# A change to a kernel

A Trainium2 kernel in raw Bass. Each change is traced through the code before it is run; then its result is given, and at the end why.

## The inputs

From the reference program:

~~~python
D_MODEL = 1024
BATCH = 1
SEQ = 256
DEPTH = 2
HEAD_DIM = 64
ROT_DIM = HEAD_DIM // 4
ROPE_THETA = 500000.0
Q_BLOCK = 128
NEG = -1e30
EPS = 1e-6
NSA_HEADS = 8
NSA_GROUPS = 2
NSA_REP = NSA_HEADS // NSA_GROUPS
CMP_LEN = 32
CMP_STRIDE = 16
CMP_HIDDEN = 256
SEL_LEN = 64
SEL_BLOCKS = 16
WINDOW = 512
DSA_HEADS = 8
IDX_HEADS = 8
IDX_DIM = 64
DSA_TOPK = 256
PEER_HEADS = 8
PEER_QDIM = 256
N_KEYS = 128
N_EXPERTS = N_KEYS * N_KEYS
PEER_HALF_TOPK = 16
PEER_TOPK = 16
PEER_TOKEN_BLOCK = 128
PLE_DIM = 256
MIX_A = NSA_HEADS * HEAD_DIM
MIX_B = DSA_HEADS * HEAD_DIM
IN_SIZES = (
    MIX_A,
    6 * NSA_GROUPS * HEAD_DIM,
    3 * NSA_HEADS,
    MIX_B,
    2 * HEAD_DIM,
    IDX_HEADS * IDX_DIM,
    IDX_DIM,
    IDX_HEADS,
    2 * D_MODEL,
)
IN_COLS = sum(IN_SIZES)
kernel_name = 'hybrid_nsa_dsa_peer_ple'
_drawn_inputs = setup_inputs
def setup_inputs(seed: int = 0) -> dict:
    key = jax.random.key(seed)
    ks = jax.random.split(key, 24)
    f32 = jnp.float32
    L = DEPTH
    def nrm(k, shape, scale):
        return jax.random.normal(k, shape, f32) * scale
    def gain(k, shape):
        return 1.0 + 0.05 * jax.random.normal(k, shape, f32)
    offset = jax.random.randint(ks[2], (BATCH, 1), 0, 1024, dtype=jnp.int32)
    positions = offset + jnp.arange(SEQ, dtype=jnp.int32)[None, :]
    return {
        'x': nrm(ks[0], (BATCH, SEQ, D_MODEL), 1.0),
        'p': nrm(ks[1], (DEPTH, BATCH, SEQ, PLE_DIM), 1.0),
        'positions': positions,
        'attn_norm': gain(ks[3], (L, D_MODEL)),
        'w_in': nrm(ks[4], (L, D_MODEL, IN_COLS), D_MODEL ** -0.5),
        'nsa_qk_gain': gain(ks[5], (L, 4, HEAD_DIM)),
        'cmp_pos': nrm(ks[6], (L, 2, CMP_LEN, HEAD_DIM), 0.1),
        'cmp_w1': nrm(ks[7], (L, 2, CMP_LEN * HEAD_DIM, CMP_HIDDEN), (CMP_LEN * HEAD_DIM) ** -0.5),
        'cmp_w2': nrm(ks[8], (L, 2, CMP_HIDDEN, HEAD_DIM), CMP_HIDDEN ** -0.5),
        'dsa_qk_gain': gain(ks[9], (L, 2, HEAD_DIM)),
        'w_branch_a': nrm(ks[10], (L, MIX_A, D_MODEL), MIX_A ** -0.5),
        'w_branch_b': nrm(ks[11], (L, MIX_B, D_MODEL), MIX_B ** -0.5),
        'w_out': nrm(ks[12], (L, D_MODEL, D_MODEL), 0.5 * D_MODEL ** -0.5),
        'ffn_norm': gain(ks[13], (L, D_MODEL)),
        'peer_wq': nrm(ks[14], (L, D_MODEL, PEER_HEADS * PEER_QDIM), D_MODEL ** -0.5),
        'peer_sub_keys': nrm(ks[15], (L, 2, N_KEYS, PEER_QDIM // 2), (PEER_QDIM // 2) ** -0.5),
        'peer_u': nrm(ks[16], (L, N_EXPERTS, D_MODEL), D_MODEL ** -0.5),
        'peer_v': nrm(ks[17], (L, N_EXPERTS, D_MODEL), PEER_HEADS ** -0.5),
        'ple_w': nrm(ks[18], (L, PLE_DIM, D_MODEL), PLE_DIM ** -0.5),
        'ple_gate_w': nrm(ks[19], (L, D_MODEL, D_MODEL), D_MODEL ** -0.5),
        'ple_norm': gain(ks[20], (L, D_MODEL)),
    }
def setup_inputs(seed=0):
    import zlib
    import numpy as np
    out = dict(_drawn_inputs(seed))
    spreads = {}
    factors = {'nsa_qk_gain': 3.166, 'dsa_qk_gain': 2.887}
    for name, (base, spread) in spreads.items():
        noise = np.random.default_rng([zlib.crc32(name.encode()), seed]).standard_normal(out[name].shape)
        drawn = base * np.exp(spread * noise) if base else spread * noise
        out[name] = jnp.asarray(drawn.astype(out[name].dtype))
    for name, factor in factors.items():
        out[name] = (out[name] * factor).astype(out[name].dtype)
    return out
~~~

## The kernel

This version passes the check below. Parts that the changes do not touch are left out, as marked.

~~~python
from contextlib import ExitStack
import concourse.bass as bass
from concourse import mybir
F32 = mybir.dt.float32
F32R = mybir.dt.float32r
BF16 = mybir.dt.bfloat16
I32 = mybir.dt.int32
U32 = mybir.dt.uint32
ALU = mybir.AluOpType
ACT = mybir.ActivationFunctionType
AX = mybir.AxisListType
P = 128
DEPTH, SEQ, D = 2, 256, 1024
NT = SEQ // P
NK = D // P
HD = 64
HEADS = 8
ROT2 = HD // 8
EPS = 1e-6
NEG = -1e30
GONE = -3e38
SCALE = HD ** -0.5
CMP_STRIDE, CMP_LEN, NCMP = 16, 32, 15
CP = 16
TOPK_ROUNDS = 64 // 8
PICKS = 16
NKEYS = 128
PLE = 256
C_NQ, C_KS, C_KW, C_DQ, C_KB, C_IQ, C_IK = 0, 512, 640, 768, 1280, 1344, 1856
C_VS, C_VW, C_CK, C_CV, C_VB, C_NG, C_IW = 1920, 2048, 2176, 2304, 2432, 2496, 2520
ROW = 2528
ROPE_SLOTS, NORM_SLOTS = 30, 21
ROW_BLOCKS = [(b * 512, min(512, ROW - b * 512)) for b in range((ROW + 511) // 512)]
BLK = 1024
B_ROW = 0
B_GATE = B_ROW + 4 * len(ROW_BLOCKS)
B_W1 = B_GATE + 16
B_BR = B_W1 + 8
B_OUT = B_BR + 8
B_WQ = B_OUT + 8
B_EXP = B_WQ + 16
NCHUNK = 128
B_PLEW = B_EXP + 2 * NCHUNK
B_PLEG = B_PLEW + 2
RING = 2
PAIRS = -(-(B_PLEG + 8) // 2)
PAIRS += -PAIRS % RING
ACT_HOTS = (1, 1)
BODY = 2
Q_GA, Q_GF, Q_GAIN, Q_CGAIN = 0, 8, 16, 16 + NORM_SLOTS * HD
Q_POS = Q_CGAIN + HD
Q_W2 = Q_POS + 32
Q_SUB = Q_W2 + 4 * HD
Q_END = Q_SUB + 2 * NKEYS
Q_PT = Q_END
Q_PLEN = Q_PT + 2 * SEQ
NPARAM = Q_PLEN + D
T_NQ, T_DQ, T_IQ, T_KS, T_KW, T_KB, T_IK = 0, 4, 8, 12, 14, 16, 17
T_SRC = [c + 128 * j for c in (C_NQ, C_DQ, C_IQ) for j in range(4)]
ITEMS = [(b, t, hf) for b in range(3) for t in range(NT) for hf in range(2)]
def build(nc, x_in, stream, params, positions, inv_freq, out):
    ctx = ExitStack()
    with ctx:
        def sb(name, shape, dt=F32):
            return ctx.enter_context(nc.sbuf_tensor(name, shape, dt))
        layer_sems = []
        def sem(name, cleared=True):
            s = ctx.enter_context(nc.semaphore(name))
            if cleared:
                layer_sems.append(s)
            return s
        ps = ctx.enter_context(nc.psum_tensor("ps", [P, 8, 512], F32))
        x = sb("x", [P, NT, D])
        hT = sb("hT", [P, NK, SEQ])
        hs = sb("hs", [P, 2, NK * SEQ], F32R)
        split = sb("split", [P, 2, 2, 2, BLK], F32R)
# ... lines 77 to 92 left out
        rest = hT[:, :, :].rearrange("p k t -> p (k t)")
# ... lines 94 to 97 left out
        G = big[:, :].rearrange("p (t i) -> p t i", t=SEQ)
        used = [0]
        def carve(n, *dims, **kw):
            a = big[:, used[0]:used[0] + n]
            used[0] += n
            assert used[0] <= SEQ * NKEYS
            return a.rearrange(*dims, **kw) if dims else a
# ... lines 105 to 110 left out
        Z = carve(2 * 16 * 2 * CP, "p (v j g n) -> p v j g n", v=2, j=16, g=2)
# ... lines 112 to 132 left out
        yT = carve(2 * 4 * SEQ, "p (m k t) -> p m k t", m=2, k=4)
# ... lines 134 to 146 left out
        which = carve(2 * NT * 128, "p (v t h k) -> p v t h k", v=2, t=NT, h=HEADS)
# ... lines 148 to 179 left out
        def bank(b, lo=0, hi=512):
            return ps[:, b, lo:hi]
# ... lines 182 to 187 left out
        pair_free = sem("pair_free", False)
# ... lines 189 to 231 left out
        yT_ready = sem("yT_ready")
# ... lines 233 to 248 left out
        hs_hi = sem("hs_hi")
        hs_lo = sem("hs_lo")
        w_hi = sem("w_hi")
        w_used = sem("w_used")
# ... lines 253 to 262 left out
        pg_ps = sem("pg_ps")
        pg_ready = sem("pg_ready")
        ENGINES = 4
        block = ctx.enter_context(nc.Block())
        @block.sync
        def _(sp):
# ... lines 269 to 273 left out
            with sp.Fori(1, DEPTH * PAIRS // RING) as turn:
                for s in range(RING):
                    need = sp.snap(turn * RING + (s + 1 - RING))
                    src = sp.snap(turn * RING + s)
                    sp.wait_ge(pair_free, need)
                    sp.dma_start(ring[:, s, :, :],
                                 stream[bass.ds(src, 1)].rearrange("o p b c -> p (o b) c")).then_inc(pair_full[s], 16)
            sp.wait_ge(layer_go, DEPTH)
            sp.dma_start(out.rearrange("o (t p) d -> p (o t) d", p=P), x[:, :, :]).then_inc(out_dma, 16)
            sp.wait_ge(out_dma, 16)
        @block.gpsimd
        def _(g):
# ... lines 286 to 307 left out
            with g.Fori(0, DEPTH) as layer:
# ... lines 309 to 323 left out
                g.drain().then_inc(layer_done, 1)
                g.wait_ge(layer_done, layer * ENGINES + ENGINES)
                g.sem_inc(layer_over, 1)
                for s in layer_sems:
# ... lines 328 to 330 left out
        def _(a):
# ... lines 332 to 336 left out
            def norm_squares():
                for t in range(NT):
                    a.activation(junk, x[:, t, :], ACT.Square, accum_out=ss[:, t:t + 1])
                    a.drain()
                a.drain().then_inc(squares, 1)
            def norm_hT(m, b0, gain):
                for j in range(4):
                    a.wait_ge(xT_ps, 4 * m + j + 1)
                    for k in (2 * j, 2 * j + 1):
                        src = bank(b0 + j, (k % 2) * SEQ, (k % 2 + 1) * SEQ)
                        ins = a.activation(hT[:, k, :], src, ACT.Copy,
                                           scale=1.0 if gain is None else par[:, gain + k:gain + k + 1])
                    ins.then_inc(hT_ready, 1)
                    if gain is not None:
                        a.drain()
                        a.activation(hs[:, 0, 2 * j * SEQ:(2 * j + 2) * SEQ], rest[:, 2 * j * SEQ:(2 * j + 2) * SEQ],
                                     ACT.Copy).then_inc(hs_hi, 1)
            with a.Fori(0, DEPTH) as layer:
                mine = params[bass.ds(layer, 1)].rearrange("o p c -> p (o c)")
                a.dma_start(par, mine[:, 0:Q_END]).then_inc(params_in, 16)
                a.dma_start(pT[:, :], mine[:, Q_PT:Q_PLEN]).then_inc(params_in, 16)
                norm_squares()
                turns = PAIRS // RING * 16
                def round_pair(p):
                    a.wait_ge(pair_full[p % RING], layer * turns + 16 * (p // RING + 1))
                    if p >= 2:
                        a.wait_ge(w_used, p - 1)
                    for blk in range(2):
                        a.activation(split[:, p % 2, blk, 0, :], ring[:, p % RING, blk, :], ACT.Copy).then_inc(w_hi, 1)
                round_pair(0)
                round_pair(1)
                a.wait_ge(params_in, 32)
                norm_hT(0, 4, Q_GA)
                for cb, (c0, w) in enumerate(ROW_BLOCKS):
                    round_pair(2 * cb + 2)
                    for t in range(NT):
                        n = cb * NT + t
                        a.wait_ge(row_ps, n + 1)
                        a.activation(rows[:, t, c0:c0 + w], bank(n % 4, 0, w), ACT.Copy).then_inc(row_ready, 1)
                    round_pair(2 * cb + 3)
                a.drain()
# ... lines 378 to 391 left out
                for n in range(9):
                    if n == 4:
                        a.wait_ge(cmp_ps, 3)
                        a.activation(hidT[:, :, :], bank(0, 256, 320).rearrange("p (f c) -> p f c", f=2),
                                     ACT.Copy).then_inc(hid_ready, 1)
                    a.wait_ge(qk_ps, n + 1)
                    a.activation(qkT[:, 2 * n:2 * n + 2, :], bank(4 + n % 4).rearrange("p (s t) -> p s t", s=2),
                                 ACT.Copy).then_inc(qk_ready, 1)
                for t in range(NT):
                    keys = (t + 1) * P
# ... lines 402 to 420 left out
                def exps(i):
                    _, t, _ = ITEMS[i]
                    a.wait_ge(sm_ready, i + 1)
                    if i >= 2:
                        a.wait_ge(pT_ps, i - 1)
                    for h in range(4):
                        ins = a.activation(prob[:, i % 2, h, 0:(t + 1) * P], sm[:, i % 2, h, 0:(t + 1) * P], ACT.Exp,
                                           scale=SCALE, bias=nmax[:, i, h:h + 1], accum_out=sums[:, i, h:h + 1])
                    a.drain().then_inc(prob_ready, 1)
                def copies(i):
                    _, t, _ = ITEMS[i]
                    a.wait_ge(pT_ps, i + 1)
                    if i >= 2:
                        a.wait_ge(o_ps, i - 1)
                    for b in range(t + 1):
                        ins = a.activation(probT[:, i % 2, b, :], bank(4 + b), ACT.Copy)
                    ins.then_inc(pT_ready, 1)
                for i in range(len(ITEMS)):
                    exps(i)
                    if i == 0:
                        a.wait_ge(pcT_ps, 1)
                        a.activation(relu[:, 0:1, :], bank(6, 0, 256).rearrange("p (h s) -> p h s", h=1),
                                     ACT.Copy).then_inc(pcT_ready, 1)
                    if i:
                        copies(i - 1)
                copies(len(ITEMS) - 1)
                for n in range(4):
                    a.wait_ge(yT_ps, n + 1)
                    a.activation(yT[:, n // 2, 2 * (n % 2):2 * (n % 2) + 2, :],
                                 bank(n).rearrange("p (k t) -> p k t", k=2), ACT.Copy).then_inc(yT_ready, 1)
                a.wait_ge(xn_ready, 2)
                norm_squares()
                norm_hT(1, 4, Q_GF)
                def key_copies(h):
                    for t in range(NT):
                        a.wait_ge(ks_ps, h * NT + t + 1)
                        a.activation(keyscore[:, t, 2 * h:2 * h + 2, :],
                                     bank(2 + t, 0, 2 * P).rearrange("p (c n) -> p c n", c=2), ACT.Copy).then_inc(ks_ready, 1)
                for n in range(HEADS):
                    a.wait_ge(q_ps, n + 1)
                    a.activation(qPT[:, 2 * n:2 * n + 2, :], bank(n % 2).rearrange("p (c t) -> p c t", c=2),
                                 ACT.Copy).then_inc(q_ready, 1)
                    if n:
                        key_copies(n - 1)
                key_copies(HEADS - 1)
                first_pair = B_EXP // 2
                def round_block(slot, blk):
                    a.activation(split[:, slot, blk, 0, :], ring[:, slot, blk, :], ACT.Copy).then_inc(hi_ready, 1)
                def gelu(j, acts, weights):
                    a.wait_ge(act_ps, acts)
                    a.wait_ge(wgt_ready, weights)
                    a.activation(act[:, j % 2, :], bank(4 + j % 2, 0, SEQ), ACT.Gelu_apprx_tanh).then_inc(act_ready, 1)
                for p, blks in ((first_pair, (0, 1)), (first_pair + 1, (0,))):
                    a.wait_ge(pair_full[p % RING], layer * turns + 16 * (p // RING + 1))
                    for blk in blks:
                        round_block(p % RING, blk)
                a.wait_ge(gexp_in, 1)
                a.activation(expo[:, :, :, :], expo[:, :, :, :], ACT.Exp).then_inc(gexp_out, 1)
                a.wait_ge(pickT_ps, 1)
                a.activation(pickT[:, 0:2, :], bank(6).rearrange("p (v t) -> p v t", v=2), ACT.Copy).then_inc(pickT_ready, 1)
                a.activation(neg2[:, :], bank(6, SEQ, 2 * SEQ), ACT.Copy, scale=-1.0)
                a.activation(pickT[:, 2, :], bank(7, 0, SEQ), ACT.Copy).then_inc(pickT_ready, 1)
                a.drain()
                a.sem_inc(g_ready, 2)
                def hots(b, step, token):
                    a.wait_ge(g_ps, step + 1)
                    for j in range(4 - ACT_HOTS[b], 4):
                        a.activation(onehot2[:, b, j, :], iota[:, :], ACT.Abs, bias=neg2[:, token(j)])
                    a.drain()
                    for j in range(4 - ACT_HOTS[b], 4):
                        ins = a.activation(onehot2[:, b, j, :], onehot2[:, b, j, :], ACT.Relu, scale=-2.0,
                                           bias=pickT[:, 2, token(j)])
                    ins.then_inc(act_hot_ready, 1)
                def table(b, step, at):
                    a.wait_ge(g_ps, step + 3)
                    a.activation(big[:, at], bank(6 + b), ACT.Copy).then_inc(g_ready, 1)
                hots(0, 0, lambda j: slice(j, j + 1))
                with a.Fori(0, SEQ // 8 - 1) as i:
# ... lines 499 to 507 left out
                with a.Fori(0, NCHUNK // BODY - 1) as i:
                    for j in range(BODY):
                        gelu(j, i * BODY + (j + 1), i * BODY + (j + 1))
                        round_block((first_pair + 1 + j) % RING, 1)
                        slot, step = (first_pair + 2 + j) % RING, (first_pair + 2 + j) // RING
                        a.wait_ge(pair_full[slot], layer * turns + (i * 16 + 16 * (step + 1)))
                        a.wait_ge(wgt_used, i * BODY + (j + 3))
                        round_block(slot, 0)
# ... lines 516 to 520 left out
                for n in range(4):
                    a.activation(pw[:, n // 2, (n % 2) * 512:(n % 2) * 512 + 512], bank(4 + n), ACT.Copy)
                a.drain()
                for t in range(NT):
                    a.activation(junk, pw[:, t, :], ACT.Square, accum_out=psq[:, t:t + 1])
                    a.drain()
                a.drain().then_inc(pw_ready, 1)
                a.wait_ge(xn_ready, 4)
                norm_squares()
                norm_hT(2, 0, None)
                a.wait_ge(pg_ps, 1)
                for n in range(4):
                    a.activation(gate[:, n // 2, (n % 2) * 512:(n % 2) * 512 + 512], bank(4 + n),
                                 ACT.Sigmoid).then_inc(pg_ready, 1)
                a.drain().then_inc(layer_done, 1)
                a.wait_ge(layer_go, layer + 1)
        @block.vector
        def _(v):
# ... lines 539 to 567 left out
            v.wait_ge(consts_pool, 1)
            def rsqrt_mean(step, src, n, meanwhile=()):
                v.tensor_scalar(rms_steps[step], src, 1.0 / n, EPS, ALU.mult, ALU.add).then_inc(rms_in, 1)
                for p in meanwhile:
                    rest_of_pair(p)
                v.wait_ge(rms_out, step + 1)
            def norm_x(m):
                v.wait_ge(squares, m + 1)
                rsqrt_mean((0, 3, 5)[m], ss[:, :], D)
                for t in range(NT):
                    ins = v.tensor_scalar(xn[:, t, :], x[:, t, :], rstd[:, t:t + 1], None, ALU.mult)
                ins.then_inc(xn_ready, 1)
            def rope(lo, hi, c, s, shape):
# ... lines 581 to 591 left out
                v.tensor_tensor(parts[1], hi, s, ALU.mult)
                v.tensor_tensor(parts[2], hi, c, ALU.mult)
                v.tensor_tensor(parts[3], lo, s, ALU.mult)
                v.drain()
                v.tensor_tensor(lo, parts[0], parts[1], ALU.subtract)
                return v.tensor_tensor(hi, parts[2], parts[3], ALU.add)
            def rest_of_hT(m):
                for j in range(4):
                    part = slice(2 * j * SEQ, (2 * j + 2) * SEQ)
                    v.wait_ge(hs_hi, 4 * m + j + 1)
                    v.tensor_tensor(hs[:, 1, part], rest[:, part], hs[:, 0, part].bitcast(F32),
                                    ALU.subtract).then_inc(hs_lo, 1)
            def rest_of(slot, block):
                return v.tensor_tensor(split[:, slot, block, 1, :], ring[:, slot, block, :],
                                       split[:, slot, block, 0, :].bitcast(F32), ALU.subtract)
            def rest_of_pair(p):
                for blk in range(2):
                    v.wait_ge(w_hi, 2 * p + blk + 1)
                    ins = rest_of(p % RING, blk)
                ins.then_inc(pair_free, 1)
            with v.Fori(0, DEPTH) as layer:
                norm_x(0)
                rest_of_pair(0)
                rest_of_hT(0)
                for p in range(1, B_GATE // 2 + 2):
                    rest_of_pair(p)
                v.wait_ge(row_ready, 2 * len(ROW_BLOCKS))
                v.wait_ge(params_in, 32)
# ... lines 620 to 705 left out
                def topk_round():
                    for t in range(NT):
                        v.max(top8[:, t, :], score[:, t, 0:(t + 1) * P])
                    v.drain()
                    for t in range(NT):
                        v.match_replace(score[:, t, 0:(t + 1) * P], top8[:, t, :], score[:, t, 0:(t + 1) * P], GONE)
                    v.drain()
                def dsa_mask():
                    for t in range(NT):
                        keys = (t + 1) * P
                        v.tensor_scalar(dmask[:, t, 0:keys], score[:, t, 0:keys], 0.5 * GONE, NEG, ALU.is_gt, ALU.mult)
                    v.drain()
                    for t in range(NT):
                        keys = (t + 1) * P
                        v.tensor_tensor(dmask[:, t, 0:keys], dmask[:, t, 0:keys], causal[:, SEQ - keys:SEQ], ALU.add)
                    v.drain()
# ... lines 722 to 745 left out
                def weighted(i):
                    b, t, hf = ITEMS[i]
                    v.wait_ge(prob_ready, i + 1)
                    v.reciprocal(coef[:, i, :], sums[:, i, :])
                    v.drain()
                    if b < 2:
                        v.tensor_tensor(coef[:, i, :], coef[:, i, :],
                                        sg[:, t, 8 * (b + 1) + 4 * hf:8 * (b + 1) + 4 * hf + 4], ALU.mult)
                        v.drain()
                    v.wait_ge(o_ps, i + 1)
                    cf = coef[:, i, :].unsqueeze(2).broadcast_to([P, 4, HD])
                    src = bank(6 + i % 2, 0, 256).rearrange("p (h d) -> p h d", h=4)
                    if b == 2:
                        v.tensor_tensor(y[:, 1, t, 256 * hf:256 * hf + 256].rearrange("p (h d) -> p h d", h=4),
                                        src, cf, ALU.mult)
                    else:
                        v.tensor_tensor(o_tmp[:, 0:256].rearrange("p (h d) -> p h d", h=4), src, cf, ALU.mult)
                        v.drain()
                        v.tensor_tensor(y[:, 0, t, 256 * hf:256 * hf + 256], y[:, 0, t, 256 * hf:256 * hf + 256],
                                        o_tmp[:, 0:256], ALU.add)
                    v.drain().then_inc(y_added, 1)
# ... lines 767 to 781 left out
                def compressed_out():
                    for t in range(NT):
                        v.wait_ge(oc_ps, t + 1)
                        v.tensor_tensor(y[:, 0, t, :].rearrange("p (h d) -> p h d", h=HEADS),
                                        bank(4 + t).rearrange("p (h d) -> p h d", h=HEADS),
                                        ccoef[:, t, :].unsqueeze(2).broadcast_to([P, HEADS, HD]), ALU.mult)
                    v.drain().then_inc(y_added, 1)
# ... lines 789 to 794 left out
                    if i == 1:
                        compressed_out()
                    if i >= 2:
                        weighted(i - 2)
                    if i < TOPK_ROUNDS:
                        topk_round()
                weighted(len(ITEMS) - 2)
                weighted(len(ITEMS) - 1)
                v.wait_ge(mg_ready, 8)
                for m in range(NK):
                    v.wait_ge(br_ps, m + 1)
                    v.tensor_tensor(gate_prod[:, 0:SEQ], bank(4 + m % 4, 0, SEQ), gateT[:, m, :], ALU.mult)
                    v.tensor_tensor(gate_prod[:, SEQ:2 * SEQ], bank(4 + m % 4, SEQ, 2 * SEQ), gateT[:, NK + m, :], ALU.mult)
                    v.drain()
                    v.tensor_tensor(mergedT[:, m, :], gate_prod[:, 0:SEQ], gate_prod[:, SEQ:2 * SEQ],
                                    ALU.add)
                    v.drain().then_inc(br_ready, 1)
                v.wait_ge(wo_ps, 1)
                for n in range(4):
                    xs = x[:, n // 2, (n % 2) * 512:(n % 2) * 512 + 512]
                    v.tensor_tensor(xs, bank(n), xs, ALU.add)
                v.drain().then_inc(xn_ready, 1)
                norm_x(1)
                rest_of_hT(1)
                first_pair = B_EXP // 2
                for first, last in ((0, 1), (1, 2), (2, 4), (4, 6), (6, 8)):
                    v.wait_ge(ks_ready, NT * last)
                    both = [(t, c) for t in range(NT) for c in range(2 * first, 2 * last)]
                    heads = [(t, h) for t in range(NT) for h in range(first, last)]
                    hs_ = slice(first, last)
# ... lines 825 to 908 left out
                def weights(j, chunk, acts, used):
                    v.wait_ge(act_ready, acts)
                    v.tensor_tensor(act[:, j % 2, :], act[:, j % 2, :], G[:, :, chunk].squeeze(2), ALU.mult)
                    v.drain()
                    v.wait_ge(wgt_used, used)
                    v.tensor_copy(wgt[:, j % 2, 0, :], act[:, j % 2, :])
                    v.drain()
                    v.tensor_tensor(wgt[:, j % 2, 1, :], act[:, j % 2, :], wgt[:, j % 2, 0, :].bitcast(F32),
                                    ALU.subtract).then_inc(wgt_ready, 1)
                with v.Fori(0, NCHUNK // BODY - 1) as i:
                    for j in range(BODY):
                        weights(j, bass.ds(i * BODY + j, 1), i * BODY + (j + 1), i * BODY + (j + 2))
                        v.wait_ge(hi_ready, i * (2 * BODY) + (2 * j + 4))
                        rest_of((first_pair + 1 + j) % RING, 1).then_inc(pair_free, 1)
                        v.wait_ge(hi_ready, i * (2 * BODY) + (2 * j + 5))
                        rest_of((first_pair + 2 + j) % RING, 0).then_inc(lo_ready, 1)
                weights(0, bass.ds(NCHUNK - 2, 1), NCHUNK - 1, NCHUNK)
                v.wait_ge(hi_ready, 2 * NCHUNK)
                rest_of((first_pair + NCHUNK - 1) % RING, 1).then_inc(pair_free, 1)
                weights(1, bass.ds(NCHUNK - 1, 1), NCHUNK, NCHUNK + 1)
                v.wait_ge(wgt_used, NCHUNK + 3)
                for n in range(4):
                    xs = x[:, n // 2, (n % 2) * 512:(n % 2) * 512 + 512]
                    v.tensor_tensor(xs, bank(n), xs, ALU.add)
                v.drain().then_inc(xn_ready, 1)
                v.wait_ge(pw_ready, 1)
                rsqrt_mean(4, psq[:, :], D)
                norm_x(2)
                v.wait_ge(plen_in, 16)
                for t in range(NT):
                    v.scalar_tensor_tensor(pw[:, t, :], pw[:, t, :], prstd[:, t:t + 1], plen,
                                           ALU.mult, ALU.mult)
                v.drain()
                v.wait_ge(pg_ready, 4)
                for t in range(NT):
# ... lines 944 to 947 left out
                v.drain().then_inc(layer_done, 1)
                v.wait_ge(layer_go, layer + 1)
        @block.tensor
        def _(pe):
            pe.wait_ge(consts_pool, 1)
            pe.wait_ge(consts_dve, 1)
            with pe.Fori(0, DEPTH) as layer:
                turns = PAIRS // RING * 16
                def block_of(n):
                    return ring[:, (n // 2) % RING, n % 2, :]
                def arrive(n):
                    if n % 2 == 0:
                        p = n // 2
                        pe.wait_ge(pair_full[p % RING], layer * turns + 16 * (p // RING + 1))
                owed = [0]
                split_read = [0]
                def settle(ins):
                    if owed[0]:
                        ins.then_inc(pair_free, owed[0])
                        owed[0] = 0
                    elif split_read[0]:
                        ins.then_inc(w_used, split_read[0])
                        split_read[0] = 0
                def norm_T(m, b0):
                    pe.wait_ge(xn_ready, [1, 3, 5][m])
                    for j in range(4):
                        for k in (2 * j, 2 * j + 1):
                            for t in range(NT):
                                ins = pe.transpose(bank(b0 + j, (k % 2) * SEQ + t * P, (k % 2) * SEQ + t * P + P),
                                                   xn[:, t, k * P:(k + 1) * P], ident[:, :])
                                settle(ins)
                        ins.then_inc(xT_ps, 1)
                    pe.wait_ge(hT_ready, 4 * (m + 1))
                PASSES = ((0, 0), (0, 1), (1, 0))
                def columns(out, slot, block):
                    for k in range(NK):
                        for n, (s_, m) in enumerate(PASSES):
                            ins = pe.matmul(out, split[:, slot, block, s_, k * P:(k + 1) * P],
                                            hs[:, m, k * SEQ:(k + 1) * SEQ], start=(k == 0 and n == 0),
                                            stop=(k == NK - 1 and n == 2))
                            settle(ins)
                    return ins
                norm_T(0, 4)
                pe.wait_ge(hs_lo, 4)
                for cb, (c0, w) in enumerate(ROW_BLOCKS):
                    for half in range(2):
                        pe.wait_ge(pair_free, layer * PAIRS + (2 * cb + half + 1))
                        for t in range(NT):
                            n = cb * NT + t
# ... lines 997 to 1009 left out
                def raw_T():
                    pe.wait_ge(cdup_ready, 1)
                    for kv in range(2):
                        for gr in range(2):
                            for t in range(NT):
                                ins = pe.transpose(bank(kv, gr * SEQ + t * P, gr * SEQ + t * P + P),
                                                   cdup[:, t, 2 * kv + gr, :], ident[:, :])
                                settle(ins)
                    ins.then_inc(cmp_ps, 1)
                for c in range(16):
# ... lines 1020 to 1022 left out
                    if c % 2 == 0:
                        pe.wait_ge(pair_free, layer * PAIRS + (blk // 2 + 1))
                    if c % 2 == 0 and c >= 4:
                        pe.wait_ge(mg_ready, c // 2 - 1)
# ... lines 1027 to 1030 left out
                def transposes(n):
                    if n >= 4:
                        pe.wait_ge(qk_ready, n - 3)
                    for s in (2 * n, 2 * n + 1):
                        for t in range(NT):
                            src = rows[:, t, T_SRC[s]:T_SRC[s] + P] if s < T_KS else kdup[:, t, s - T_KS, :]
                            ins = pe.transpose(bank(4 + n % 4, (s % 2) * SEQ + t * P, (s % 2) * SEQ + t * P + P),
                                               src, ident[:, :])
                            settle(ins)
                    ins.then_inc(qk_ps, 1)
                def hidden(kv, b):
                    for j in range(16):
                        if j % 4 == 0:
                            arrive(B_W1 + 4 * kv + j // 4)
                        ins = pe.matmul(ps[0:2 * CP, b, 0:256], Z[:, kv, j, :, :].rearrange("p g n -> p (g n)"),
                                        block_of(B_W1 + 4 * kv + j // 4).rearrange("p (j c) -> p j c", j=4)[:, j % 4, :],
                                        start=(j == 0), stop=(j == 15))
                        settle(ins)
                        if j == 7:
                            ins.then_inc(pair_free, 1)
                    owed[0] += 1
                    ins.then_inc(cmp_ps, 1)
                def hidden_T(kv, b):
                    pe.wait_ge(hid_ready, 2 * kv + 1)
                    for half in range(2):
                        ins = pe.transpose(bank(b, 256 + 32 * half, 288 + 32 * half),
                                           hrow[0:2 * CP, kv, half * P:(half + 1) * P], ident[0:2 * CP, 0:2 * CP])
                        settle(ins)
                    ins.then_inc(cmp_ps, 1)
# ... lines 1060 to 1073 left out
                def side(h):
                    return (h % 2) * HD
# ... lines 1076 to 1113 left out
                def prob_T(i):
                    _, t, _ = ITEMS[i]
                    pe.wait_ge(prob_ready, i + 1)
                    if i == 0:
                        pe.wait_ge(y_added, 1)
                    if i >= 1:
                        pe.wait_ge(pT_ready, i)
                    for b in range(t + 1):
                        for j in range(4):
                            ins = pe.transpose(bank(4 + b, j * P, (j + 1) * P), prob[:, i % 2, j, b * P:(b + 1) * P],
                                               ident[:, :])
                    ins.then_inc(pT_ps, 1)
                def outputs(i):
                    b, t, hf = ITEMS[i]
                    pe.wait_ge(pT_ready, i + 1)
                    if i >= 2:
                        pe.wait_ge(y_added, i)
                    for j in range(4):
                        col = (C_VS + (4 * hf + j) // 4 * HD, C_VW + (4 * hf + j) // 4 * HD, C_VB)[b]
                        for kb in range(t + 1):
                            ins = pe.matmul(bank(6 + i % 2, j * HD, (j + 1) * HD),
                                            probT[:, i % 2, kb, j * P:(j + 1) * P], rows[:, kb, col:col + HD],
                                            start=(kb == 0), stop=(kb == t))
                    ins.then_inc(o_ps, 1)
# ... lines 1138 to 1160 left out
                    m = n // 2
                    for k in (2 * (n % 2), 2 * (n % 2) + 1):
                        for t in range(NT):
                            ins = pe.transpose(bank(n, (k % 2) * SEQ + t * P, (k % 2) * SEQ + t * P + P),
                                               y[:, m, t, k * P:(k + 1) * P], ident[:, :])
                    ins.then_inc(yT_ps, 1)
                pe.wait_ge(yT_ready, 4)
                for m in range(NK):
                    if m >= 4:
                        pe.wait_ge(br_ready, m - 3)
                    for br in range(2):
                        blk = B_BR + 2 * (m // 2) + br
                        if m % 2 == 0:
                            arrive(blk)
                        wv = block_of(blk).rearrange("p (k c) -> p k c", k=4)
                        for k in range(4):
                            ins = pe.matmul(bank(4 + m % 4, br * SEQ, (br + 1) * SEQ),
                                            wv[:, k, (m % 2) * P:(m % 2 + 1) * P], yT[:, br, k, :],
                                            start=(k == 0), stop=(k == 3))
                            settle(ins)
                    ins.then_inc(br_ps, 1)
                    owed[0] += m % 2
                def streamed(blk, b0, left, nk):
                    for k in range(nk):
                        arrive(blk + k)
                        for n in range(4):
                            t = n // 2
                            ins = pe.matmul(bank(b0 + n), left[:, k, t * P:(t + 1) * P],
                                            block_of(blk + k)[:, (n % 2) * 512:(n % 2) * 512 + 512],
                                            start=(k == 0), stop=(k == nk - 1))
                            settle(ins)
                        if k % 2 and k < nk - 1:
                            ins.then_inc(pair_free, 1)
                    owed[0] += 1
                    return ins
                pe.wait_ge(br_ready, NK)
                streamed(B_OUT, 0, mergedT, NK).then_inc(wo_ps, 1)
                norm_T(1, 4)
                sub = par[:, Q_SUB:Q_SUB + 2 * NKEYS].rearrange("p (s n) -> p s n", s=2)
                def key_scores(h):
                    pe.wait_ge(q_ready, h + 1)
                    for t in range(NT):
                        if h:
                            pe.wait_ge(ks_ready, (h - 1) * NT + t + 1)
                        for s in range(2):
                            ins = pe.matmul(bank(2 + t, s * P, (s + 1) * P), qPT[:, 2 * h + s, t * P:(t + 1) * P],
                                            sub[:, s, :], start=True, stop=True)
                            settle(ins)
                        ins.then_inc(ks_ps, 1)
# ... lines 1210 to 1226 left out
                for n in range(4):
                    ins = pe.matmul(bank(n), zero16[:, 0:P], zero16[:, :], start=True, stop=False,
                                    skip_group_check=True)
                    settle(ins)
                first_pair = B_EXP // 2
                def pre_act(b, slot, block):
                    return columns(bank(4 + b, 0, SEQ), slot, block)
                pe.sem_inc(wgt_used, 3)
                pe.wait_ge(hs_lo, 8)
                pe.wait_ge(pair_free, layer * PAIRS + (first_pair + 1))
                for c in range(2):
                    pre_act(c, first_pair % RING, c).then_inc(act_ps, 1)
                pe.wait_ge(picks_ready, 1)
                for w in range(3):
                    for t in range(NT):
# ... lines 1242 to 1255 left out
                def product(b, slot, block, last=False):
                    for n in range(4):
                        t = n // 2
                        for s_, m in PASSES:
                            ins = pe.matmul(bank(n), wgt[:, b, s_, t * P:(t + 1) * P],
                                            split[:, slot, block, m, (n % 2) * 512:(n % 2) * 512 + 512],
                                            start=False, stop=last and s_ == 1, skip_group_check=True)
                    return ins
                def chunk(i, j):
                    slot = (first_pair + 1 + j) % RING
                    pe.wait_ge(lo_ready, i * BODY + (j + 1))
                    pe.wait_ge(wgt_ready, i * BODY + (j + 3))
                    product(j % 2, slot, 0).then_inc(wgt_used, 1)
                    pe.wait_ge(pair_free, layer * PAIRS + (i * BODY + (first_pair + j + 2)))
                    return slot
                with pe.Fori(0, NCHUNK // BODY - 1) as i:
# ... lines 1272 to 1275 left out
                product(0, (first_pair + NCHUNK - 1) % RING, 0).then_inc(wgt_used, 1)
                pe.wait_ge(pair_free, layer * PAIRS + (first_pair + NCHUNK))
                pe.wait_ge(wgt_ready, NCHUNK + 2)
                product(1, (first_pair + NCHUNK - 1) % RING, 1, True).then_inc(wgt_used, 1)
                streamed(B_PLEW, 4, pT[:, :].rearrange("p (k t) -> p k t", k=2), 2).then_inc(pw_ps, 1)
                norm_T(2, 0)
                pe.wait_ge(pw_ready, 1)
                streamed(B_PLEG, 4, hT, NK).then_inc(pg_ps, 1)
                for p in range((B_PLEG + 8) // 2, PAIRS):
                    pe.wait_ge(pair_full[p % RING], layer * turns + 16 * (p // RING + 1))
                    owed[0] += 1
                pe.drain().then_inc(pair_free, owed[0])
                pe.drain().then_inc(layer_done, 1)
                pe.wait_ge(layer_go, layer + 1)
def _stream(i):
    import numpy as np
    blocks = np.zeros((DEPTH, PAIRS * 2, P, BLK), np.float32)
    w_in = i["w_in"]
    cuts = [(0, 512), (512 + 256, 512 + 384), (512 + 512, 512 + 640), (1304, 1816), (1816, 1880), (1944, 2456),
            (2456, 2520), (512 + 384, 512 + 512), (512 + 640, 512 + 768), (512, 640), (640, 768), (1880, 1944),
            (1280, 1304), (2520, 2528)]
    for l in range(DEPTH):
        b = blocks[l]
        rows = np.concatenate([w_in[l][:, lo:hi] for lo, hi in cuts], axis=1).reshape(4, 2, P, ROW)
        for cb, (c0, w) in enumerate(ROW_BLOCKS):
            v = b[B_ROW + 4 * cb:B_ROW + 4 * cb + 4].reshape(4, P, 2, 512)
            v[:, :, :, :w] = rows[:, :, :, c0:c0 + w].transpose(0, 2, 1, 3)
        def columns(w):
            return w.reshape(NK, P, -1, P).transpose(2, 1, 0, 3).reshape(-1, P, BLK)
        b[B_GATE:B_GATE + 16] = columns(w_in[l][:, 2528:])
        for v in range(2):
            b[B_W1 + 4 * v:B_W1 + 4 * v + 4] = i["cmp_w1"][l][v].reshape(4, 4, P, 256).transpose(0, 2, 1, 3).reshape(4, P, BLK)
        for m, name in enumerate(("w_branch_a", "w_branch_b")):
            b[B_BR + m:B_BR + 8:2] = i[name][l].reshape(4, P, 4, 256).transpose(2, 1, 0, 3).reshape(4, P, BLK)
        b[B_OUT:B_OUT + 8] = i["w_out"][l].reshape(8, P, D)
        b[B_WQ:B_WQ + 16] = columns(i["peer_wq"][l])
        u = i["peer_u"][l].reshape(NCHUNK, P, NK, P).transpose(0, 3, 2, 1).reshape(NCHUNK, P, BLK)
        v = i["peer_v"][l].reshape(NCHUNK, P, D)
        e = b[B_EXP:B_EXP + 2 * NCHUNK]
        e[0:2] = u[0:2]
        e[2:254:2], e[3:254:2] = v[0:126], u[2:128]
        e[254:256] = v[126:128]
        b[B_PLEW:B_PLEW + 2] = i["ple_w"][l].reshape(2, P, D)
        b[B_PLEG:B_PLEG + 8] = i["ple_gate_w"][l].reshape(8, P, D)
    return np.ascontiguousarray(blocks.reshape(DEPTH * PAIRS, 2, P, BLK).transpose(0, 2, 1, 3))
# ... lines 1321 to 1337 left out
def kernel(**inputs):
# ... lines 1339 to 1356 left out
    args = [nc.dram_tensor(n, a.shape, mybir.dt.from_np(a.dtype), kind="ExternalInput").ap() for n, a in arrays.items()]
    o = nc.dram_tensor("out_0", (1, SEQ, D), F32, kind="ExternalOutput").ap()
# ... lines 1359 to 1362 left out
~~~

## The check

Each version is built for the chip and then run in the instruction-level simulator with its race detector on. The run must end, and the outputs must be finite and agree with the reference within bounds. A version can fail by a data race, a semaphore race, a deadlock, NaN or inf, wrong values, a read of memory that it has not written, or a refusal by the build. The simulator fills memory that was never written with NaN and refuses most reads of bytes that still belong to an earlier tile.

## Change 1, to the kernel above

~~~diff
--- before.py
+++ after.py
@@ -43,6 +43,7 @@
 B_PLEW = B_EXP + 2 * NCHUNK
 B_PLEG = B_PLEW + 2
 RING = 2
+SPLIT_PAIRS = [*range(B_W1 // 2), *range(B_BR // 2, B_OUT // 2), *range(B_PLEG // 2, B_PLEG // 2 + 4)]
 PAIRS = -(-(B_PLEG + 8) // 2)
 PAIRS += -PAIRS % RING
 ACT_HOTS = (1, 1)
@@ -347,10 +348,9 @@
                         ins = a.activation(hT[:, k, :], src, ACT.Copy,
                                            scale=1.0 if gain is None else par[:, gain + k:gain + k + 1])
                     ins.then_inc(hT_ready, 1)
-                    if gain is not None:
-                        a.drain()
-                        a.activation(hs[:, 0, 2 * j * SEQ:(2 * j + 2) * SEQ], rest[:, 2 * j * SEQ:(2 * j + 2) * SEQ],
-                                     ACT.Copy).then_inc(hs_hi, 1)
+                    a.drain()
+                    a.activation(hs[:, 0, 2 * j * SEQ:(2 * j + 2) * SEQ], rest[:, 2 * j * SEQ:(2 * j + 2) * SEQ],
+                                 ACT.Copy).then_inc(hs_hi, 1)
             with a.Fori(0, DEPTH) as layer:
                 mine = params[bass.ds(layer, 1)].rearrange("o p c -> p (o c)")
                 a.dma_start(par, mine[:, 0:Q_END]).then_inc(params_in, 16)
@@ -359,8 +359,9 @@
                 turns = PAIRS // RING * 16
                 def round_pair(p):
                     a.wait_ge(pair_full[p % RING], layer * turns + 16 * (p // RING + 1))
-                    if p >= 2:
-                        a.wait_ge(w_used, p - 1)
+                    q = SPLIT_PAIRS.index(p)
+                    if q >= 2:
+                        a.wait_ge(w_used, q - 1)
                     for blk in range(2):
                         a.activation(split[:, p % 2, blk, 0, :], ring[:, p % RING, blk, :], ACT.Copy).then_inc(w_hi, 1)
                 round_pair(0)
@@ -443,11 +444,19 @@
                                      ACT.Copy).then_inc(pcT_ready, 1)
                     if i:
                         copies(i - 1)
+                    if i in (6, 8):
+                        round_pair(B_BR // 2 + (i - 6) // 2)
                 copies(len(ITEMS) - 1)
                 for n in range(4):
                     a.wait_ge(yT_ps, n + 1)
                     a.activation(yT[:, n // 2, 2 * (n % 2):2 * (n % 2) + 2, :],
                                  bank(n).rearrange("p (k t) -> p k t", k=2), ACT.Copy).then_inc(yT_ready, 1)
+                    a.drain()
+                    a.activation(hs[:, 0, 2 * n * SEQ:(2 * n + 2) * SEQ],
+                                 yT[:, n // 2, 2 * (n % 2):2 * (n % 2) + 2, :].rearrange("p k t -> p (k t)"),
+                                 ACT.Copy).then_inc(hs_hi, 1)
+                for p in range(B_BR // 2 + 2, B_OUT // 2):
+                    round_pair(p)
                 a.wait_ge(xn_ready, 2)
                 norm_squares()
                 norm_hT(1, 4, Q_GF)
@@ -527,7 +536,10 @@
                 a.drain().then_inc(pw_ready, 1)
                 a.wait_ge(xn_ready, 4)
                 norm_squares()
+                round_pair(B_PLEG // 2)
                 norm_hT(2, 0, None)
+                for p in range(B_PLEG // 2 + 1, B_PLEG // 2 + 4):
+                    round_pair(p)
                 a.wait_ge(pg_ps, 1)
                 for n in range(4):
                     a.activation(gate[:, n // 2, (n % 2) * 512:(n % 2) * 512 + 512], bank(4 + n),
@@ -595,18 +607,18 @@
                 v.drain()
                 v.tensor_tensor(lo, parts[0], parts[1], ALU.subtract)
                 return v.tensor_tensor(hi, parts[2], parts[3], ALU.add)
-            def rest_of_hT(m):
+            def rest_of_hT(m, src=rest):
                 for j in range(4):
                     part = slice(2 * j * SEQ, (2 * j + 2) * SEQ)
                     v.wait_ge(hs_hi, 4 * m + j + 1)
-                    v.tensor_tensor(hs[:, 1, part], rest[:, part], hs[:, 0, part].bitcast(F32),
+                    v.tensor_tensor(hs[:, 1, part], src[:, part], hs[:, 0, part].bitcast(F32),
                                     ALU.subtract).then_inc(hs_lo, 1)
             def rest_of(slot, block):
                 return v.tensor_tensor(split[:, slot, block, 1, :], ring[:, slot, block, :],
                                        split[:, slot, block, 0, :].bitcast(F32), ALU.subtract)
             def rest_of_pair(p):
                 for blk in range(2):
-                    v.wait_ge(w_hi, 2 * p + blk + 1)
+                    v.wait_ge(w_hi, 2 * SPLIT_PAIRS.index(p) + blk + 1)
                     ins = rest_of(p % RING, blk)
                 ins.then_inc(pair_free, 1)
             with v.Fori(0, DEPTH) as layer:
@@ -798,8 +810,11 @@
                         weighted(i - 2)
                     if i < TOPK_ROUNDS:
                         topk_round()
+                    if i in (8, 10):
+                        rest_of_pair(B_BR // 2 + (i - 8) // 2)
                 weighted(len(ITEMS) - 2)
                 weighted(len(ITEMS) - 1)
+                rest_of_hT(1, yT.rearrange("p m k t -> p (m k t)"))
                 v.wait_ge(mg_ready, 8)
                 for m in range(NK):
                     v.wait_ge(br_ps, m + 1)
@@ -809,13 +824,15 @@
                     v.tensor_tensor(mergedT[:, m, :], gate_prod[:, 0:SEQ], gate_prod[:, SEQ:2 * SEQ],
                                     ALU.add)
                     v.drain().then_inc(br_ready, 1)
+                    if m in (1, 3):
+                        rest_of_pair(B_BR // 2 + 2 + m // 2)
                 v.wait_ge(wo_ps, 1)
                 for n in range(4):
                     xs = x[:, n // 2, (n % 2) * 512:(n % 2) * 512 + 512]
                     v.tensor_tensor(xs, bank(n), xs, ALU.add)
                 v.drain().then_inc(xn_ready, 1)
                 norm_x(1)
-                rest_of_hT(1)
+                rest_of_hT(2)
                 first_pair = B_EXP // 2
                 for first, last in ((0, 1), (1, 2), (2, 4), (4, 6), (6, 8)):
                     v.wait_ge(ks_ready, NT * last)
@@ -934,6 +951,10 @@
                 v.wait_ge(pw_ready, 1)
                 rsqrt_mean(4, psq[:, :], D)
                 norm_x(2)
+                rest_of_pair(B_PLEG // 2)
+                rest_of_hT(3)
+                for p in range(B_PLEG // 2 + 1, B_PLEG // 2 + 4):
+                    rest_of_pair(p)
                 v.wait_ge(plen_in, 16)
                 for t in range(NT):
                     v.scalar_tensor_tensor(pw[:, t, :], pw[:, t, :], prstd[:, t:t + 1], plen,
@@ -1164,22 +1185,24 @@
                             ins = pe.transpose(bank(n, (k % 2) * SEQ + t * P, (k % 2) * SEQ + t * P + P),
                                                y[:, m, t, k * P:(k + 1) * P], ident[:, :])
                     ins.then_inc(yT_ps, 1)
-                pe.wait_ge(yT_ready, 4)
+                pe.wait_ge(hs_lo, 8)
                 for m in range(NK):
                     if m >= 4:
                         pe.wait_ge(br_ready, m - 3)
                     for br in range(2):
                         blk = B_BR + 2 * (m // 2) + br
-                        if m % 2 == 0:
-                            arrive(blk)
-                        wv = block_of(blk).rearrange("p (k c) -> p k c", k=4)
+                        if m % 2 == 0 and br == 0:
+                            pe.wait_ge(pair_free, layer * PAIRS + (blk // 2 + 1))
                         for k in range(4):
-                            ins = pe.matmul(bank(4 + m % 4, br * SEQ, (br + 1) * SEQ),
-                                            wv[:, k, (m % 2) * P:(m % 2 + 1) * P], yT[:, br, k, :],
-                                            start=(k == 0), stop=(k == 3))
-                            settle(ins)
+                            for q, (s_, p_) in enumerate(PASSES):
+                                at = k * 256 + (m % 2) * P
+                                ins = pe.matmul(bank(4 + m % 4, br * SEQ, (br + 1) * SEQ),
+                                                split[:, blk // 2 % 2, br, s_, at:at + P],
+                                                hs[:, p_, (4 * br + k) * SEQ:(4 * br + k + 1) * SEQ],
+                                                start=(k == 0 and q == 0), stop=(k == 3 and q == 2))
+                                settle(ins)
                     ins.then_inc(br_ps, 1)
-                    owed[0] += m % 2
+                    split_read[0] += m % 2
                 def streamed(blk, b0, left, nk):
                     for k in range(nk):
                         arrive(blk + k)
@@ -1192,6 +1215,20 @@
                         if k % 2 and k < nk - 1:
                             ins.then_inc(pair_free, 1)
                     owed[0] += 1
+                    return ins
+                def streamed_parts(blk, b0, left):
+                    for k in range(NK):
+                        if k % 2 == 0:
+                            pe.wait_ge(pair_free, layer * PAIRS + ((blk + k) // 2 + 1))
+                        for n in range(4):
+                            t = n // 2
+                            for q, (s_, m) in enumerate(PASSES):
+                                at = k * SEQ + t * P
+                                ins = pe.matmul(bank(b0 + n), left[:, s_, at:at + P],
+                                                split[:, (blk + k) // 2 % 2, k % 2, m, (n % 2) * 512:(n % 2) * 512 + 512],
+                                                start=(k == 0 and q == 0), stop=(k == NK - 1 and q == 2))
+                                settle(ins)
+                        split_read[0] += k % 2
                     return ins
                 pe.wait_ge(br_ready, NK)
                 streamed(B_OUT, 0, mergedT, NK).then_inc(wo_ps, 1)
@@ -1232,7 +1269,7 @@
                 def pre_act(b, slot, block):
                     return columns(bank(4 + b, 0, SEQ), slot, block)
                 pe.sem_inc(wgt_used, 3)
-                pe.wait_ge(hs_lo, 8)
+                pe.wait_ge(hs_lo, 12)
                 pe.wait_ge(pair_free, layer * PAIRS + (first_pair + 1))
                 for c in range(2):
                     pre_act(c, first_pair % RING, c).then_inc(act_ps, 1)
@@ -1280,7 +1317,8 @@
                 streamed(B_PLEW, 4, pT[:, :].rearrange("p (k t) -> p k t", k=2), 2).then_inc(pw_ps, 1)
                 norm_T(2, 0)
                 pe.wait_ge(pw_ready, 1)
-                streamed(B_PLEG, 4, hT, NK).then_inc(pg_ps, 1)
+                pe.wait_ge(hs_lo, 16)
+                streamed_parts(B_PLEG, 4, hs).then_inc(pg_ps, 1)
                 for p in range((B_PLEG + 8) // 2, PAIRS):
                     pe.wait_ge(pair_full[p % RING], layer * turns + 16 * (p // RING + 1))
                     owed[0] += 1
~~~

### Trace

1. Hunks in order.
 - `SPLIT_PAIRS`: the pairs whose weights are split.
 - `norm_hT`: the hs high copy is now unconditional (`hs_hi`).
 - `round_pair`: the `w_used` wait goes by list index.
 - ACT attention loop: pairs of B_BR rounded at i = 6, 8; yT copied to hs[:,0]; the remaining B_BR pairs rounded.
 - ACT end of layer: four B_PLEG pairs rounded.
 - V: `rest_of_hT(m, src)`, `w_hi` index; new `rest_of_pair` calls at i = 8, 10, at m = 1, 3, and at the layer end; `rest_of_hT` renumbered.
 - PE: branch matmuls read split and hs; `streamed_parts` is new; `hs_lo` waits become 8, 12, 16.

2. Constants. There are 5 row blocks, so B_GATE=20, B_W1=36, B_BR=44, B_OUT=52, B_WQ=60, B_EXP=76, B_PLEW=332, B_PLEG=334. The blocks end at 342, giving 171 pairs, padded to PAIRS=172. SPLIT_PAIRS is 0..17, 22..25, 167..170, with indices 0..17, 18..21, 22..25. Plain pairs are 18..21, 26..37, 166 and 171; the experts own 38..165.

3. hs counts. `hs_hi` reaches 4, 8 (yT), 12, 16. V waits `4 * m + j + 1` with m = 0, 1, 2, 3, and `hs_lo` reaches the same totals. PE waits 4, 8, 12, 16. For yT, n covers flat k indices 2n and 2n+1, since 4*(n//2)+2*(n%2)=2n; PE reads `(4 * br + k) * SEQ`. These agree. `a.drain()` stands between the yT write and its re-read, which the Trainium skill's vector engine page calls for in spirit (a same-engine read after write needs ordering; its ScalarE accumulator case is measured stale).

4. Is hs overwritten while PE still reads it? The first ACT write follows `yT_ps`, issued after the row and gate matmuls; matmuls complete in program order (Trainium skill, tensor engine page). The second follows `xT_ps` of norm_T(1), after the branches. The third follows norm_T(2), after the experts. Closed.

5. `w_used` and `w_hi`. Eighteen early releases, if the partly hidden gate loop still gives them, let index 18 wait 17 and index 19 wait 18. Pair 24 waits 19, released by the first matmul of m=2, which needs only `pair_free` for pair 23. Pair 25 waits 20, released at m=4, which needs `br_ready` 1 and pair 24. V splits 24 after m=1 and 25 after m=3, and PE needs 25 only at m=6. No cycle. The 22nd release comes in the first matmul of `streamed(B_OUT...)`. Pairs 167..170 wait 21, 22, 23, 24; the last two are released at k=2 and k=4. The final release stays pending, and nothing waits for it.

6. Attention loop. V at i=8 has passed weighted(6), which needs copies(6) in ACT's i=7, after round_pair(22). At i=10, weighted(8) needs copies(8), after round_pair(23). Neither `rest_of_pair` stalls in a cycle.

7. Branch matmuls. Both operands are F32R. `at = k * 256 + (m % 2) * P` matches the old "p (k c)" view with c=256, and the split index is block br of the pair. Each half of the bank opens with start at k=0, q=0 and finishes before the other opens. Right. PE banks 0..3 in B_OUT were guarded by `yT_ready`; `hs_lo` 8 now follows the same ACT copies. Closed.

8. Expert split buffers. ACT rounds pair 38 after `q_ps`, which follows all branch reads. At the end, ACT rounds 167 after `xn_ready` 4, which follows V's wait on `wgt_used` 131, that is all products. No overwrite of live split data. Whether hidden views alias split or hs (lines 77 to 97 left out) cannot be seen.

9. `pair_free` order. SP loads pair p once the count reaches p-1, that is when pairs 0..p-2 are free. The counter has two incrementers on the printed lines, PE and V, so each handover between them must be ordered.
 - Pairs 17 to 18: PE waited for 18 frees first. Ordered.
 - Pairs 21 to 22: PE's owed free of 21 goes out on a settled instruction after `hidden`. V frees 22 after weighted(6), hence after `o_ps` 7, later on PE. The exact place is partly hidden, but hidden_T itself settles.
 - Pairs 25 to 26: PE waited for 26 frees at m=6. Ordered.
 - Pairs 165 to 166: PE waited for the expert frees. Ordered.

10. Handover 166 to 167, with real numbers in layer 0. The experts leave the count at 166. `streamed(B_PLEW...)` has nk=2, so `if k % 2 and k < nk - 1` never fires; it only does `owed[0] += 1`. The increment for 166 goes out on the first transpose of `norm_T(2, 0)`, behind `pe.wait_ge(xn_ready, 5)`. V gives `xn_ready` 5 in `norm_x(2)` and goes straight to `rest_of_pair(B_PLEG // 2)`, which increments `pair_free` for 167.

11. Does V's increment wait on that transpose? V needs `w_hi` 45 and 46. ACT gives them in `round_pair(B_PLEG // 2)`, placed before `norm_hT(2, 0, None)`, so before any wait on `xT_ps`. ACT's waits there are `pair_full` for 167 (SP needs count 166, already met), `w_used` 21 (met in the branch phase) and `xn_ready` 4. None includes PE's first transpose. The two increments, PE's for 166 and V's for 167, are unordered.

12. Who waits there? SP's wait for pair 168 is `need` = 167. It was written for the free of 166, since slot 0 holds that pair. Either increment lifts 166 to 167, so the wait can be met by V's instead. In the old code PE made both increments in order.

13. Are the bytes harmed? V reached this point after `pw_ready`, which follows ACT's reads of banks 4..7 once PLEW was done, so PE's reads of slot 0 are over. If SP passes on V's increment, the ring data is still safe. SP for 169 needs 168, both increments. PE's wait for 167 needs 168, also both. So no data race and no wrong value; the fault is only in the semaphore. On likely timing the short transpose lands before V's two 1024-column subtractions, but nothing enforces it.

14. Rest of the tail. V splits hT after `hs_hi` 13..16, fed by `xT_ps`; PE waits `hs_lo` 16, then `pair_free` 168, 169, 170, 171. Pair 171 is waited for by PE and freed on the drain with owed 1, for a total of 172. No deadlock.

15. Weighing. Data, counts, operands and deadlock checks close on the printed lines. What remains is the wait at 167, which two unordered increments from PE and V can meet. The ordering is missing on every schedule, so a detector that follows ordering rather than luck should report it in layer 0. The forecast is a semaphore race on `pair_free`. The doubt is whether the detector tolerates the benign case.

Verdict before the run: it fails with a semaphore race (chance of passing: 22 in 100).

### Result

The version failed with a semaphore race.

~~~text
SemaphoreRace: SP (I-4134) waits for semaphore $107 pair_free >= 167, which can be met by DVE (I-2105) (incremented it to 167) and also by PE (I-3980) (incremented it to 168): on hardware the wait may pass after either.
~~~

## Trying a fix

Steps 10 to 12 found it: DVE (I-2105) frees pair 167, PE (I-3980) frees 166, and SP (I-4134) waits for `pair_free >= 167`. V's release must follow PE's; placed after `rest_of_hT(3)`, it does so through `xT_ps` and `hs_hi`.

~~~diff
--- before.py
+++ after.py
@@ -952,6 +952,6 @@
                 rsqrt_mean(4, psq[:, :], D)
                 norm_x(2)
+                rest_of_hT(3)
                 rest_of_pair(B_PLEG // 2)
-                rest_of_hT(3)
                 for p in range(B_PLEG // 2 + 1, B_PLEG // 2 + 4):
                     rest_of_pair(p)
~~~

PE's release rides on the first transpose, before `xT_ps`; ACT's `hs_hi` follows that count, and V waits for it before freeing 167. No cycle appears: ACT rounds 167 before `norm_hT(2, 0, None)`, and PE waits for `hs_lo` 16 before 168 on `pair_free`. All counts stay. Handovers 170 to 171 and into layer 1 are ordered. A hidden alias of `hs` or `split` in the tail is the main remaining risk. Chance of passing: 80 in 100.

The patched version passed the check.

The run confirms that `rest_of_pair(B_PLEG // 2)` behind `rest_of_hT(3)` clears the reported race and that no second fault shows in the check; the patched version was not run on a chip. The patch cures the fault with a real order. It gives up the overlap of pair 167's low parts and its release with the last transposes, since V now first waits for all four `hs_hi` counts. The feared alias of `hs` or `split` rested on left-out lines.

## Why change 1 failed

The rule comes from the message: one wait must not be open to different increments when nothing orders the one that it did not count after the wait or after those that it counted. Before the change PE freed both pairs in order, so the increment for 167 always came after the one for 166.

On the code, only the checker objects: DVE is past `pw_ready`, by which time PE's reads of slot 0 should be over. ACT's wait on `pw_ps` is left out, and no chip run is shown.

The trace in hindsight. The forecast was right. Steps 10 to 12 decided it. Step 13 is false in "On likely timing the short transpose lands before V's two 1024-column subtractions": in the failing run DVE's increment came first. Step 13's claim that slot 0 is no longer read rests on the left-out `pw_ps` wait. Step 5 leans partly on the left-out lines of the gate loop, and step 9 on the left-out calls of `hidden` and `hidden_T`, whose bodies are printed; so step 15 is false where it says that the data, counts, operands and deadlock checks "close on the printed lines". Step 9's list also leaves out the handover from pair 37 to 38. The result settles step 15's doubt whether the detector tolerates a case with harmless data, and the patched version's pass bears out the missing order as the fault.

To carry over. When a change moves the freeing of some ring pairs from one engine to another on a shared counting semaphore, check at each handover that the last increment of the old engine, at the instruction that really carries it, is ordered before the first increment of the new one, or that the new engine's increment comes only after the wait that the old one's is meant to meet.
